# A change to a kernel

A Trainium2 kernel in raw Bass. Each change is traced through the code before it is run; then its result is given, and at the end why.

## The inputs

From the reference program:

~~~python
D_MODEL = 2048
BATCH = 1
SEQ = 256
DEPTH = 1
DEC_BATCH = 1
DEC_SEQ = 32
PAST_LEN = 256
CHUNK = 64
Q_BLOCK = 128
ROPE_THETA = 500000.0
EPS = 1e-6
A_HEADS = 8
A_KV_HEADS = 2
A_HEAD_DIM = 128
A_ROT = A_HEAD_DIM // 4
A_WIDTH = A_HEADS * A_HEAD_DIM
IDX_HEADS = 16
IDX_DIM = 64
IDX_ROT = IDX_DIM // 4
TOPK_MAX = 256
B_HEADS = 8
Q_LORA = 512
KV_LORA = 512
NOPE_DIM = 128
ROPE_DIM = 64
V_DIM = 128
B_WIDTH = B_HEADS * V_DIM
SPLIT_SIZES = (A_WIDTH, A_KV_HEADS * A_HEAD_DIM, A_KV_HEADS * A_HEAD_DIM, A_WIDTH,
               IDX_HEADS * IDX_DIM, IDX_DIM, IDX_HEADS,
               Q_LORA, KV_LORA, ROPE_DIM, B_WIDTH, 2 * D_MODEL)
PROJ_WIDTH = sum(SPLIT_SIZES)
kernel_name = 'dsa_mla_gated_hybrid_stream_step'
_drawn_inputs = setup_inputs
def setup_inputs(seed: int = 0) -> dict:
    key = jax.random.key(seed)
    ks = jax.random.split(key, 20)
    f32 = jnp.float32
    nrm = lambda k, shape, s: jax.random.normal(k, shape, f32) * s
    return {
        'x_prompt': nrm(ks[0], (BATCH, SEQ, D_MODEL), 1.0),
        'x_sample': nrm(ks[1], (DEC_BATCH, DEC_SEQ, D_MODEL), 1.0),
        'cache_a_k': nrm(ks[2], (DEPTH, DEC_BATCH, PAST_LEN, A_KV_HEADS, A_HEAD_DIM), 1.0),
        'cache_a_v': nrm(ks[3], (DEPTH, DEC_BATCH, PAST_LEN, A_KV_HEADS, A_HEAD_DIM), 1.0),
        'cache_idx_k': nrm(ks[4], (DEPTH, DEC_BATCH, PAST_LEN, IDX_DIM), 1.0),
        'cache_mla_ckv': nrm(ks[5], (DEPTH, DEC_BATCH, PAST_LEN, KV_LORA), 1.0),
        'cache_mla_krope': nrm(ks[6], (DEPTH, DEC_BATCH, PAST_LEN, ROPE_DIM), 1.0),
        'norm_g': 1.0 + nrm(ks[7], (DEPTH, D_MODEL), 0.01),
        'w_in': nrm(ks[8], (DEPTH, D_MODEL, PROJ_WIDTH), D_MODEL ** -0.5),
        'w_uq': nrm(ks[9], (DEPTH, Q_LORA, B_HEADS, NOPE_DIM + ROPE_DIM), Q_LORA ** -0.5),
        'q_norm_g': 1.0 + nrm(ks[10], (DEPTH, Q_LORA), 0.01),
        'kv_norm_g': 1.0 + nrm(ks[11], (DEPTH, KV_LORA), 0.01),
        'w_uk': nrm(ks[12], (DEPTH, KV_LORA, B_HEADS, NOPE_DIM), KV_LORA ** -0.5),
        'w_uv': nrm(ks[13], (DEPTH, KV_LORA, B_HEADS, V_DIM), KV_LORA ** -0.5),
        'w_o_a': nrm(ks[14], (DEPTH, A_WIDTH, D_MODEL), A_WIDTH ** -0.5),
        'w_o_b': nrm(ks[15], (DEPTH, B_WIDTH, D_MODEL), B_WIDTH ** -0.5),
        'w_out': nrm(ks[16], (DEPTH, D_MODEL, D_MODEL), D_MODEL ** -0.5),
        'final_g': 1.0 + nrm(ks[17], (D_MODEL,), 0.01),
    }
def setup_inputs(seed=0):
    import zlib
    import numpy as np
    out = dict(_drawn_inputs(seed))
    spreads = {}
    factors = {'cache_mla_krope': 3.687,
     'norm_g': 5.558,
     'q_norm_g': 8.0,
     'kv_norm_g': 5.511,
     'final_g': 5.651}
    for name, (base, spread) in spreads.items():
        noise = np.random.default_rng([zlib.crc32(name.encode()), seed]).standard_normal(out[name].shape)
        drawn = base * np.exp(spread * noise) if base else spread * noise
        out[name] = __import__('jax').numpy.asarray(drawn.astype(out[name].dtype))
    for name, factor in factors.items():
        out[name] = (out[name] * factor).astype(out[name].dtype)
    return out
~~~

## The kernel

This version passes the check below. Parts that the changes do not touch are left out, as marked.

~~~python
from contextlib import ExitStack
import numpy as np
import concourse.bass as bass
from concourse import mybir
F32 = mybir.dt.float32
F32R = mybir.dt.float32r
ALU = mybir.AluOpType
ACT = mybir.ActivationFunctionType
AX_X = mybir.AxisListType.X
P = 128
D_MODEL = 2048
SEQ, DEC, PAST = 256, 32, 256
NTOK = DEC + SEQ
NKEY = PAST + NTOK
# ... lines 15 to 17 left out
A_HEADS, A_KV, A_DIM = 8, 2, 128
GRP = A_HEADS // A_KV
IDX_HEADS, IDX_DIM = 16, 64
B_HEADS, NOPE, ROPE = 8, 128, 64
LORA = 512
KD = D_MODEL // P
KL = LORA // P
KH = KD // 2
# ... lines 26 to 28 left out
TAKEN = -3e38
A_SCALE = A_DIM ** -0.5
B_SCALE = (NOPE + ROPE) ** -0.5
COL_AQ, COL_AK, COL_AV, COL_AGATE, COL_IQ, COL_IK, COL_IW, COL_CQ, COL_CKV, COL_KR, COL_BGATE, COL_MG, PROJ = (
    0, 1024, 1280, 1536, 2560, 3584, 3648, 3664, 4176, 4688, 4752, 5776, 9872)
# ... lines 34 to 53 stand in the diff
    def add(self, ins):
        ins.then_inc(self.sem, 1)
# ... lines 56 to 60 left out
        self.it, self.per, self.start = it, per, self.n
    def leave(self, turns):
        assert self.n - self.start == self.per, (self.n - self.start, self.per)
        self.n, self.it = self.start + self.per * turns, None
def attention_units():
# ... lines 66 to 68 left out
        units += [("A", kind, h) for h in range(GRP * g, GRP * g + GRP) for kind in (1, 2)]
    for g in range(2):
# ... lines 71 to 76 stand in the diff
KEY_TILES = [[(0, P, 0), (P, P, 1), (2 * P, DEC, 2)], [(0, P, 3)], [(0, P, 3), (P, P, 4)]]
V_TILES = [0, P, NEW, PROMPT, PROMPT + P]
# ... lines 79 to 83 left out
def hybrid_layer(nc, d):
# ... lines 85 to 94 left out
    with ctx:
        def sem(name):
            return ctx.enter_context(nc.semaphore(name))
        def at(name, shape, offset, dtype=F32):
            t = nc.alloc_sbuf_tensor_at(name, shape, dtype, offset=offset)
            end = offset + 4 * int(np.prod(shape[1:]))
            assert end <= nc.sbuf_usable_end, (name, end)
            return t, end
        def row(start, *parts):
            made = []
            for name, shape, *dtype in parts:
                t, start = at(name, shape, start, *dtype)
# ... lines 107 to 160 stand in the diff
        raw_landed = [sem(f"raw_landed{i}") for i in range(RAW)]
        hi_done, lo_done, step_done = sem("hi_done"), sem("lo_done"), sem("step_done")
        pair_read, stage_used = sem("pair_read"), sem("stage_used")
        x_landed = [sem(f"x_landed{i}") for i in range(3)]
        consts_landed, past_landed, va_landed = sem("consts_landed"), sem("past_landed"), sem("va_landed")
        ckv_past_landed, res_landed, fg_landed = sem("ckv_past_landed"), sem("res_landed"), sem("fg_landed")
# ... lines 167 to 170 left out
        idx_ready, relu_done, idx_added = sem("idx_ready"), sem("relu_done"), sem("idx_added")
        lora_copied, sq_done, sumsq_ready, lat_var_done, lat_root_done, lat_normed = (
            sem(n) for n in ("lora_copied", "sq_done", "sumsq_ready", "lat_var_done", "lat_root_done", "lat_normed"))
# ... lines 174 to 179 stand in the diff
        pt_ready, pt_copied, o_ready, o_copied = (sem(n) for n in ("pt_ready", "pt_copied", "o_ready", "o_copied"))
        bias_done = sem("bias_done")
        uq_ready, uq_copied, q_roped = sem("uq_ready"), sem("uq_copied"), sem("q_roped")
        uk_ready, uk_copied, uv_ready, uv_copied = (sem(n) for n in ("uk_ready", "uk_copied", "uv_ready", "uv_copied"))
        gate_copied, gate_used, mg_exp, mg_done = (sem(n) for n in ("gate_copied", "gate_used", "mg_exp", "mg_done"))
        y_ready, y_read, m_done = sem("y_ready"), sem("y_read"), sem("m_done")
        hT_copied, ht_ready, h_added, h_squared, h_ready = (
# ... lines 187 to 189 left out
        kv_out, ckv_out, y_out = sem("kv_out"), sem("ckv_out"), sem("y_out")
        block = ctx.enter_context(nc.Block())
        def landed(step, it=0):
            return 16 * (step // RAW + 1) + (16 if step % RAW < 2 else 0) + 16 * it
        @block.sync
        def _(sp):
# ... lines 196 to 203 left out
            def load_w_in(group, turns, col):
                with sp.Fori(0, turns) as it:
                    for j in range(4):
                        load(steps_of(group) + j, w_in[:, KH * (j % 2):KH * (j % 2) + KH,
                                                       bass.ds(it * 512 + (col + 256 * (j // 2)), 256)], it)
            for half in range(2):
                dst = raw[:, half, :].rearrange("p (k n) -> p k n", k=KH)
                for m, col in enumerate((COL_IK, COL_KR)):
                    sp.dma_start(dst[:, :, m * P:(m + 1) * P],
                                 w_in[:, KH * half:KH * half + KH, col:col + P]).then_inc(raw_landed[half], 16)
            for j in range(8):
                col = COL_IQ + 256 * (j // 2)
# ... lines 216 to 228 stand in the diff
                for j in range(4):
                    w = (w_oa, w_ob)[j % 2]
                    load(STEP_Y + j, w[:, :, bass.ds(it * 512 + 256 * (j // 2), 256)], it)
            with sp.Fori(0, 4) as it:
# ... lines 233 to 240 stand in the diff
        @block.gpsimd
        def _(pool):
            pool.memset(ones[:], 1.0).then_inc(ones_set, 1)
# ... lines 244 to 278 left out
        def _(pe):
            def three(out, hi, lo, x_h, x_l, first, last):
                nc.tensor.matmul(out, hi, x_h, start=first, stop=False)
                nc.tensor.matmul(out, hi, x_l, start=False, stop=False)
                return nc.tensor.matmul(out, lo, x_h, start=False, stop=last)
# ... lines 284 to 298 stand in the diff
                for half in range(2):
                    half_group(steps_of(group) + half, group, half, x_hi, x_lo, it)
            def w_in_groups(group, turns):
                with pe.Fori(0, turns) as it:
                    for j in range(2):
                        w_in_group(group + j, it)
# ... lines 305 to 344 left out
            for u, (tt, heads) in enumerate(IDX_UNITS):
# ... lines 346 to 348 left out
                for i, h in enumerate(heads):
                    last = nc.tensor.matmul(ps[0:n, 4 + u % 4, i * nk:(i + 1) * nk], iq_t[:, h // 2, t0:t0 + n],
                                            ik_t[:, h % 2, k0:k0 + nk], start=True, stop=True)
                last.then_inc(idx_ready, 1)
# ... lines 353 to 358 stand in the diff
                    last = nc.tensor.matmul(ps[:, 4 + b, 0:NTOK], ones[:], sq_z[:, b, k, :],
                                            start=k == 0, stop=k == KL - 1)
                last.then_inc(sumsq_ready, 1)
            pe.wait_ge(ckv_past_landed, 16)
            for b in range(2):
                for k in range(2):
                    for t in range(2):
# ... lines 366 to 373 stand in the diff
                last.then_inc(tok_ready, 1)
# ... lines 375 to 389 left out
            def turn_probs(u):
# ... lines 391 to 396 stand in the diff
            def values(u):
# ... lines 398 to 400 left out
                    pe.wait_ge(o_copied, u)
# ... lines 402 to 407 stand in the diff
                            v = vb[0:nk, t, hh * P:(hh + 1) * P]
# ... lines 409 to 412 left out
                        last = nc.tensor.matmul(ps[:, 7, width * i:width * (i + 1)], v,
# ... lines 414 to 422 stand in the diff
                    if u > first:
# ... lines 424 to 433 stand in the diff
                hi, lo = weights(step, KL)
                for i in range(3):
# ... lines 436 to 438 left out
                    for k in range(KL):
                        cols = slice(i * P, (i + 1) * P)
# ... lines 441 to 463 left out
            for n in range(10):
# ... lines 465 to 479 left out
                if w == 4:
                    pe.wait_ge(uv_ready, n + 1)
                    pe.sem_inc(step_done, 1)
# ... lines 483 to 490 stand in the diff
                if isinstance(it, int) and group == 0:
                    pe.wait_ge(pair_read, G_END)
                else:
                    pe.wait_ge(y_read, 2 * group + b - 1 + 4 * it)
                hi, lo = weights(step, KH)
                for m in range(2):
                    for k in range(KH):
                        cols = slice(m * P, (m + 1) * P)
# ... lines 499 to 506 stand in the diff
                    branch_out(STEP_Y + j, j // 2, j % 2, it)
            def out_group(j, it=0):
                for half in range(2):
                    step = STEP_OUT + 2 * j + half
# ... lines 511 to 534 left out
        def _(act):
            def split_hi(step, it=0):
                act.wait_ge(raw_landed[step % RAW], landed(step, it))
                if step >= 2:
                    act.wait_ge(step_done, step - 1 + RAW * it)
                n = 1536 if STEP_UQ <= step < STEP_UK else 2048
                nc.scalar.copy(w_hi[:, step % 2, 0:n], raw[:, step % RAW, 0:n]).then_inc(hi_done, 1)
            def group_ready(group, it=0):
                act.wait_ge(step_done, steps_of(group) + 2 + RAW * it)
# ... lines 544 to 599 left out
            for u, (tt, heads) in enumerate(IDX_UNITS):
# ... lines 601 to 603 left out
                n, width = TOK[tt][1], KEYS[tt][1] * len(heads)
# ... lines 605 to 611 stand in the diff
                nc.scalar.copy(lat_tiles[:, 2 * (g - G_CQ):2 * (g - G_CQ) + 2, :], pair(g)).then_inc(pair_read, 1)
# ... lines 613 to 616 left out
            for b in range(2):
# ... lines 618 to 620 left out
                nc.scalar.copy(ckv_hi[:, 2 * b:2 * b + 2, 0:PAST],
# ... lines 622 to 631 stand in the diff
            def exponentials(u):
                branch, kind, _ = UNITS[u]
                nk = KEYS[kind][1]
# ... lines 635 to 640 stand in the diff
                                     accum_out=sum_p[:, u % 2:u % 2 + 1]).then_inc(p_ready, 1)
            def copy_turned(u):
                act.wait_ge(pt_ready, u + 1)
# ... lines 644 to 649 stand in the diff
                if full < len(tiles):
# ... lines 651 to 664 stand in the diff
                for i in range(3):
# ... lines 666 to 674 left out
            for h in range(B_HEADS):
                act.wait_ge(uk_ready, h + 1)
                nc.scalar.copy(kb_t[:, h, :].rearrange("p (a t) -> p a t", a=2),
                               ps[:, 2 * (h % 2):2 * (h % 2) + 2, 0:NKEY // 2]).then_inc(uk_copied, 1)
# ... lines 679 to 686 stand in the diff
            def merge_exp(group, it=0):
                group_ready(group, it)
                gate_stage_free(group, it)
                nc.scalar.activation(gate_e[:, group % 2, :, :], pair(group), ACT.Exp,
                                     scale=-1.0).then_inc(pair_read, 1)
            for half in range(2):
# ... lines 693 to 699 stand in the diff
                    merge_exp(G_MG + j - 1, it)
# ... lines 701 to 725 left out
            def to_h_stage(j):
# ... lines 727 to 729 left out
                nc.scalar.copy(h_stage[:, j % 2, :, :], pair(j)).then_inc(hT_copied, 1)
            def squares(j):
                act.wait_ge(h_added, j + 1)
# ... lines 733 to 739 stand in the diff
            act.wait_ge(m_done, 8)
# ... lines 741 to 748 left out
            squares(6)
# ... lines 750 to 755 stand in the diff
            def settled(ins):
                dve.wait_ge(dve_self, own.add(ins))
            def split_lo(step, it=0):
                dve.wait_ge(hi_done, step + 1 + RAW * it)
                n = 1536 if STEP_UQ <= step < STEP_UK else 2048
                nc.vector.tensor_tensor(w_lo[:, step % 2, 0:n], raw[:, step % RAW, 0:n],
                                        w_hi[:, step % 2, 0:n].bitcast(F32), ALU.subtract).then_inc(lo_done, 1)
            def refine(r, v, t):
                settled(nc.vector.tensor_tensor(t, r, r, ALU.mult))
                settled(nc.vector.tensor_tensor(t, t, v, ALU.mult))
                settled(nc.vector.tensor_scalar(t, t, -0.5, 1.5, ALU.mult, ALU.add))
                settled(nc.vector.tensor_tensor(r, r, t, ALU.mult))
            nc.vector.memset(ss[:], 1.0).then_inc(ss_cleared, 1)
            dve.wait_ge(ss_done, 3)
# ... lines 770 to 776 stand in the diff
            split_lo(0)
# ... lines 778 to 836 left out
            for u, (tt, heads) in enumerate(IDX_UNITS):
                dve.wait_ge(relu_done, u + 1)
                n, nk = TOK[tt][1], KEYS[tt][1]
                for i, h in enumerate(heads):
# ... lines 841 to 845 left out
                    else:
                        ins = nc.vector.scalar_tensor_tensor(out=s, in0=r, scalar=w, in1=s, op0=ALU.mult, op1=ALU.add)
# ... lines 848 to 858 left out
            def selection(tt):
                n, nk = TOK[tt][1], KEYS[tt][1]
                w = work[0:n, tt, 0:nk]
                settled(nc.vector.tensor_tensor(w, w, score[0:n, tt, 0:nk], ALU.not_equal))
# ... lines 863 to 869 stand in the diff
                    take_eight(tt, r)
# ... lines 871 to 878 left out
            for b in range(2):
                dve.wait_ge(past_lat_hi, b + 1)
                cols = slice(2 * b, 2 * b + 2)
                nc.vector.tensor_tensor(ckv_lo[:, cols, 0:PAST], ps[:, 6 + b, :].rearrange("p (k t) -> p k t", k=2),
                                        ckv_hi[:, cols, 0:PAST].bitcast(F32), ALU.subtract).then_inc(past_lat_lo, 1)
# ... lines 884 to 889 stand in the diff
                                                   scalar=lora_g[:, b, k:k + 1], in1=lat_r[:, b, :], op0=ALU.mult,
                                                   op1=ALU.mult).then_inc(lat_normed, 1)
            dve.wait_ge(lat_normed, 2 * KL)
            dve.wait_ge(lat_hi, 1)
            nc.vector.tensor_tensor(cq_lo[:], lora_z[:, 0, :, :], cq_hi[:].bitcast(F32), ALU.subtract).then_inc(lat_lo, 1)
# ... lines 895 to 900 stand in the diff
                dve.wait_ge(scores_ready, u + 1)
                if branch == "A":
                    nc.vector.tensor_tensor_reduce(out=masked[:, i, 0:nk], in0=ps[:, bank, 0:nk], in1=work[:, kind, 0:nk],
                                                   scale=1.0, scalar=TAKEN, op0=ALU.add, op1=ALU.max,
# ... lines 905 to 910 left out
                nc.vector.tensor_scalar(neg_mx[:, i:i + 1], mx[:, i:i + 1], -(A_SCALE if branch == "A" else B_SCALE),
# ... lines 912 to 917 stand in the diff
                                        ALU.mult).then_inc(pn_ready, 1)
            def copy_out(u):
                branch, kind, h = UNITS[u]
                t0, n = TOK[kind]
# ... lines 922 to 925 left out
                                                ps[:, 7, 0:P].rearrange("p (h t) -> p h t", h=4))
# ... lines 927 to 942 stand in the diff
            shape = [P, 4, NTOK]
# ... lines 944 to 949 left out
            dve.wait_ge(ckv_out, 48)
            for n in range(10):
                dve.wait_ge(uv_ready, n + 1)
# ... lines 953 to 977 stand in the diff
            def gated(group, it=0):
                dve.wait_ge(pair_read, group + 1 + 2 * it)
# ... lines 980 to 1030 left out
            split_lo(STEP_OUT)
            merge_b(7)
# ... lines 1033 to 1063 stand in the diff
    for kind, (width, rot) in enumerate(((A_DIM, A_DIM // 4), (IDX_DIM, IDX_DIM // 4), (ROPE, ROPE))):
        half = rot // 2
# ... lines 1066 to 1105 left out
~~~

## The check

Each version is built for the chip and then run in the instruction-level simulator with its race detector on. The run must end, and the outputs must be finite and agree with the reference within bounds. A version can fail by a data race, a semaphore race, a deadlock, NaN or inf, wrong values, a read of memory that it has not written, or a refusal by the build. The simulator fills memory that was never written with NaN and refuses most reads of bytes that still belong to an earlier tile. The race detector takes semaphore waits and drains, with what follows from them, as order. Queue order serves between TensorE's matmuls and transposes, except in the row-tile case below; on another engine it does not order a compute instruction's write after an earlier compute instruction's read, whatever the distance. It also counts as data races, when nothing orders them, two engines on one PSUM bank and 32-partition quadrant, reads included; two matmuls from different row tiles of one tiling mode into one bank and quadrant; and two Pool instructions in which different Q7 cores both read or both write the same 16 partitions, the cores being counted from each operand's start partition. A wait on an engine's compute instruction covers its earlier compute instructions. Most reads of SBUF or PSUM bytes last written under another tensor's name are refused, padding included.

## Change 1, to the kernel above

~~~diff
--- before.py
+++ after.py
@@ -34,20 +34,25 @@
 TOK = [(0, DEC), (DEC, P), (DEC + P, P)]
 NEW = PAST
 PROMPT = PAST + DEC
+DVE_LAST, ACT_LAST = (1, 0), 2
 RAW = 4
-G_SMALL, G_IQ, G_AQ, G_AK, G_AV, G_CQ, G_MG, G_GATE, G_END = 0, 1, 5, 9, 10, 11, 15, 31, 39
+G_SMALL, G_IQ, G_AQ, G_AK, G_AV, G_CQ, G_FILL_A, G_FILL_B, G_MG, G_GATE, G_END = 0, 1, 5, 9, 10, 11, 15, 19, 23, 31, 39
 STEP_CQ = 2 * G_CQ
-STEP_UQ = 2 * G_MG
+STEP_FILL_A = 2 * G_FILL_A
+STEP_UQ = 2 * G_FILL_B
 STEP_UK = STEP_UQ + 4
 STEP_UV = STEP_UK + 2
-STEP_MG = STEP_UV + 2
-STEP_GATE = STEP_MG + 32
+STEP_FILL_B = STEP_UV + 2
+LATE = STEP_FILL_B - STEP_UQ
+STEP_MG = STEP_FILL_B + 8
+STEP_GATE = STEP_MG + 16
 STEP_Y = STEP_GATE + 16
 STEP_OUT = STEP_Y + 16
-STEP_END = STEP_OUT + 16
-LATE = STEP_MG - STEP_UQ
 def steps_of(group):
-    return 2 * group + (LATE if group >= G_MG else 0)
+    return 2 * group + (LATE if group >= G_FILL_B else 0)
+def merge_tile(group):
+    return {G_FILL_A: 8, G_FILL_B: 0, G_MG: 16}[max(g for g in (G_FILL_A, G_FILL_B, G_MG) if g <= group)] \
+        + 2 * (group - max(g for g in (G_FILL_A, G_FILL_B, G_MG) if g <= group))
 class Tally:
     def __init__(self, sem):
         self.sem, self.n, self.it, self.per = sem, 0, None, 0
@@ -71,6 +76,10 @@
         units.append(("B", 0, g))
         units += [("B", kind, h) for h in range(4 * g, 4 * g + 4) for kind in (1, 2)]
     return units
+PIECES = 16
+def pieces(turn, turns, filled):
+    left = PIECES - filled
+    return range(filled + turn * left // turns, filled + (turn + 1) * left // turns) if turn >= 0 else ()
 UNITS = attention_units()
 N_A = sum(u[0] == "A" for u in UNITS)
 KEYS = [(0, PAST + DEC), (PROMPT, P), (PROMPT, 2 * P)]
@@ -107,54 +116,60 @@
                 start = -(-start // 32) * 32
                 made.append(t)
             return (*made, start)
-        (x_hi, x_lo, raw, w_hi, w_lo, ident, ones, rope_tab, norm_g, lora_g, ss, var, root, rstd, newton,
+        (x_hi, x_lo, raw, w_hi, w_lo, ident, ones, rope_tab, norm_g, lora_g, ss, var, root, rstd,
          mx, neg_mx, sum_p, inv_p, o_base) = row(
             -(-nc.sbuf_base // 64) * 64,
             ("x_hi", [P, KD, NTOK], F32R), ("x_lo", [P, KD, NTOK], F32R), ("raw", [P, RAW, 2048]),
             ("w_hi", [P, 2, 2048], F32R), ("w_lo", [P, 2, 2048], F32R), ("ident_sb", [P, P]), ("ones", [P, P]),
             ("rope_sb", [P, 6, NTOK]), ("norm_g_sb", [P, KD]), ("lora_g", [P, 2, KL]), ("ss", [P, 4]),
-            ("var", [P, 4]), ("root", [P, 4]), ("rstd", [P, 4]), ("newton", [P, 4]), ("mx", [P, 2]),
+            ("var", [P, 4]), ("root", [P, 4]), ("rstd", [P, 4]), ("mx", [P, 2]),
             ("neg_mx", [P, 2]), ("sum_p", [P, 2]), ("inv_p", [P, 2]))
         o_t, arena = at("o_t", [P, 16, NTOK], o_base)
         sq_z, lat_var, lat_r, lat_t, _ = row(
             o_base, ("sq_z", [P, 2, KL, NTOK]), ("lat_var", [P, 2, NTOK]), ("lat_r", [P, 2, NTOK]),
             ("lat_t", [P, 2, NTOK]))
-        final_g, h_stage, h_sq, h_ss, _ = row(
-            o_base, ("final_g_sb", [P, D_MODEL]), ("h_stage", [P, 2, 2, NTOK]), ("h_sq", [P, 256]),
-            ("h_ss", [P, 3, 8]))
-        kr_t, probs, masked, probs_t, r1 = row(
-            arena, ("kr_t", [P, 2, NKEY]), ("probs", [P, 2, PAST + DEC]), ("masked", [P, 2, PAST + DEC]),
-            ("probs_t", [P, 2, 3, P]))
-        ckv_past, score, s_end = row(arena + 8 * NKEY, ("ckv_past", [P, 2, LORA]), ("score", [P, 3, PAST + DEC]))
-        assert s_end <= r1
-        (aq_t, ka_t, va_past, kv_tok, work, iw_tok, top8, ik_tok, kr_tok, r4) = row(
-            r1, ("aq_t", [P, 8, NTOK]), ("ka_t", [P, A_KV, NKEY]), ("va_past", [P, 2, 256]),
-            ("kv_tok", [P, 3, 512]), ("work", [P, 3, PAST + DEC]),
+        og_lo, _ = at("og_lo", [P, 16, NTOK], o_base, F32R)
+        at_x = arena + 8 * NKEY
+        at_f = at_x + 18432
+        at_y = at_f + 32 * NTOK
+        at_v = at_y + 32 * NTOK + 32 * NKEY + 16 * NTOK
+        kr_t, _ = at("kr_t", [P, 2, NKEY], arena)
+        x_tok, _ = at("x_tok", [P, 3, D_MODEL], at_y)
+        x_sq, _ = at("x_sq", [P, 2, D_MODEL], at_x)
+        probs_a, masked, probs_ta, aq_t, ka_t, va_past, kv_tok, work, at_l = row(
+            at_y, ("probs_a", [P, 2, PAST + DEC]), ("masked", [P, 2, PAST + DEC]), ("probs_ta", [P, 2, 3, P]),
+            ("aq_t", [P, 8, NTOK]), ("ka_t", [P, A_KV, NKEY]), ("va_past", [P, 2, 256]), ("kv_tok", [P, 3, 512]),
+            ("work", [P, 3, PAST + DEC]))
+        cq_hi, cq_lo, ckv_tok, iw_tok, top8, ik_tok, kr_tok, _ = row(
+            at_l, ("cq_hi", [P, KL, NTOK], F32R), ("cq_lo", [P, KL, NTOK], F32R), ("ckv_tok", [P, 3, LORA]),
             ("iw_tok", [P, 3, IDX_HEADS]), ("top8", [P, 2, 8]), ("ik_tok", [P, 3, P]), ("kr_tok", [P, 3, ROPE]))
-        iq_t, r5 = at("iq_t", [P, 8, NTOK], r4)
-        lora_z, _ = at("lora_z", [P, 2, KL, NTOK], r4)
-        (z_stage, z_shuf, z_cos, ik_t, ik_z, kr_swap, relu_ring, k_past, idx_past, kr_past, _) = row(
-            r5, ("z_stage", [P, 2, 2, NTOK]), ("z_shuf", [P, 2, NTOK]), ("z_cos", [P, 2, NTOK]),
-            ("ik_t", [P, 2, NKEY]), ("ik_z", [P, NTOK]), ("kr_swap", [P, NTOK]), ("relu_ring", [P, 4, 512]),
-            ("k_past", [P, 2, 256]), ("idx_past", [P, 2, 2 * IDX_DIM]), ("kr_past", [P, 2, 2 * ROPE]))
-        cq_hi, cq_lo, ckv_tok, r6 = row(
-            r5, ("cq_hi", [P, KL, NTOK], F32R), ("cq_lo", [P, KL, NTOK], F32R), ("ckv_tok", [P, 3, LORA]))
-        qr_z, vb, v_end = row(r4, ("qr_z", [P, 4, NTOK]), ("vb", [P, 5, 1024]))
+        ckv_past, score, s_end = row(at_y, ("ckv_past", [P, 2, LORA]), ("score", [P, 3, PAST + DEC]))
+        relu_ring, _ = at("relu_ring", [P, 4, 512], at_l)
+        k_past, idx_past, kr_past, _ = row(
+            at_l + 32 * NTOK, ("k_past", [P, 2, 256]), ("idx_past", [P, 2, 2 * IDX_DIM]), ("kr_past", [P, 2, 2 * ROPE]))
+        iq_t, _ = at("iq_t", [P, 8, NTOK], at_f)
+        lora_z, _ = at("lora_z", [P, 2, KL, NTOK], at_f)
+        z_stage, z_shuf, z_cos, ik_t, ik_z, kr_swap, _ = row(
+            at_x, ("z_stage", [P, 2, 2, NTOK]), ("z_shuf", [P, 2, NTOK]), ("z_cos", [P, 2, NTOK]),
+            ("ik_t", [P, 2, NKEY]), ("ik_z", [P, NTOK]), ("kr_swap", [P, NTOK]))
+        ckv_hi, ckv_lo, _ = row(at_x, ("ckv_hi", [P, KL, NKEY], F32R), ("ckv_lo", [P, KL, NKEY], F32R))
+        probs_b, probs_tb, p_end = row(at_x, ("probs_b", [P, 2, PAST + DEC]), ("probs_tb", [P, 2, 3, P]))
+        assert p_end <= at_f - 32 * NTOK
+        qn_t, kb_t, qr_z, v_start = row(
+            at_y, ("qn_t", [P, 8, NTOK]), ("kb_t", [P, B_HEADS, NKEY]), ("qr_z", [P, 4, NTOK]))
+        assert v_start == at_v
         qr_t = qr_z
-        qr_swap, _ = at("qr_swap", [P, 4, NTOK], r4 + 16 * NTOK)
-        ckv_hi, ckv_lo, _ = row(
-            max(r6, v_end), ("ckv_hi", [P, KL, NKEY], F32R), ("ckv_lo", [P, KL, NKEY], F32R))
-        qn_t, kb_t, b1 = row(r1, ("qn_t", [P, 8, NTOK]), ("kb_t", [P, B_HEADS, NKEY]))
-        assert b1 <= r4
-        merge_g, og_hi, og_lo, gate_e, gate_x, _ = row(
-            arena, ("merge_g", [P, 32, NTOK]), ("og_hi", [P, 16, NTOK], F32R), ("og_lo", [P, 16, NTOK], F32R),
-            ("gate_e", [P, 2, 2, NTOK]), ("gate_x", [P, 2, 2, NTOK]))
-        y_a, _ = at("y_a", [P, 2, NTOK], o_base)
-        y_b, _ = at("y_b", [P, 2, NTOK], o_base + 8 * NTOK)
+        vb, _ = at("vb", [P, 5, 1024], at_v)
+        qr_swap, _ = at("qr_swap", [P, 4, NTOK], at_l + 32 * NTOK)
+        merge_g, _ = at("merge_g", [P, 32, NTOK], at_f - 32 * NTOK)
+        og_hi, gate_e, gate_x, y_a, y_b, _ = row(
+            at_y + 64 * NTOK, ("og_hi", [P, 16, NTOK], F32R), ("gate_e", [P, 2, 2, NTOK]),
+            ("gate_x", [P, 2, 2, NTOK]), ("y_a", [P, 2, NTOK]), ("y_b", [P, 2, NTOK]))
         m_hi, m_lo = x_hi, x_lo
-        x_tok, _ = at("x_tok", [P, 3, D_MODEL], r1)
-        x_sq, _ = at("x_sq", [P, 2, D_MODEL], r4)
-        h_tok, _ = at("h_tok", [P, 3, D_MODEL], arena)
+        h_tok, _ = at("h_tok", [P, 3, D_MODEL], at_f - 32 * NTOK)
+        final_g, h_stage, h_sum, h_sq, h_ss, _ = row(
+            at_y + 64 * NTOK, ("final_g_sb", [P, D_MODEL]), ("h_stage", [P, 2, 2, NTOK]),
+            ("h_sum", [P, 2, 3, 256]), ("h_sq", [P, 256]), ("h_ss", [P, 3, 8]))
         ps = ctx.enter_context(nc.psum_tensor("ps", [P, 8, 512], F32))
         def pair(n):
             return ps[:, 2 * (n % 2):2 * (n % 2) + 2, 0:NTOK]
@@ -174,6 +189,7 @@
         lat_hi, lat_lo, past_lat_ready, past_lat_hi, past_lat_lo, tok_ready, tok_copied = (
             sem(n) for n in ("lat_hi", "lat_lo", "past_lat_ready", "past_lat_hi", "past_lat_lo", "tok_ready",
                              "tok_copied"))
+        h_weighted, h_rstd, h_ready_act = sem("h_weighted"), sem("h_rstd"), sem("h_ready_act")
         ones_set, ss_cleared, h_cleared = sem("ones_set"), sem("ss_cleared"), sem("h_cleared")
         scores_ready, scores_read, neg_ready, p_ready, pn_ready = (
             sem(n) for n in ("scores_ready", "scores_read", "neg_ready", "p_ready", "pn_ready"))
@@ -216,13 +232,15 @@
                 load(steps_of(G_IQ) + j, w_in[:, KH * (j % 2):KH * (j % 2) + KH, col:col + 256])
             load_w_in(G_AQ, 3, COL_AQ)
             load_w_in(G_CQ, 2, COL_CQ)
+            load_w_in(G_FILL_A, 2, COL_MG + P * merge_tile(G_FILL_A))
             for j in range(4):
                 load(STEP_UQ + j, w_uq[:, :, 384 * j:384 * j + 384], part=slice(0, 4 * 384))
             for j in range(2):
                 load(STEP_UK + j, w_uk[:, :, 512 * j:512 * j + 512])
             for j in range(2):
                 load(STEP_UV + j, w_uv[:, :, 512 * j:512 * j + 512])
-            load_w_in(G_MG, 8, COL_MG)
+            load_w_in(G_FILL_B, 2, COL_MG + P * merge_tile(G_FILL_B))
+            load_w_in(G_MG, 4, COL_MG + P * merge_tile(G_MG))
             load_w_in(G_GATE, 2, COL_AGATE)
             load_w_in(G_GATE + 4, 2, COL_BGATE)
             with sp.Fori(0, 4) as it:
@@ -233,8 +251,12 @@
                 for j in range(4):
                     load(STEP_OUT + j, w_out[:, KH * (j % 2):KH * (j % 2) + KH,
                                              bass.ds(it * 512 + 256 * (j // 2), 256)], it)
-            for tt, (t0, n) in enumerate(TOK):
-                sp.wait_ge(h_ready, tt + 1)
+            for i, tt in enumerate((*DVE_LAST, ACT_LAST)):
+                (t0, n) = TOK[tt]
+                if tt == ACT_LAST:
+                    sp.wait_ge(h_ready_act, 1)
+                else:
+                    sp.wait_ge(h_ready, i + 1)
                 dst = d["y_sample"] if tt == 0 else d["y_prompt"][t0 - DEC:t0 - DEC + n, :]
                 sp.dma_start(dst, h_tok[0:n, tt, :]).then_inc(y_out, 16)
             sp.wait_ge(y_out, 48)
@@ -284,15 +306,26 @@
             def weights(step, k):
                 cols = 1536 if STEP_UQ <= step < STEP_UK else 2048
                 return [w[:, step % 2, 0:cols].rearrange("p (k n) -> p k n", k=k) for w in (w_hi, w_lo)]
+            def half_tile(step, group, half, m, x_h, x_l):
+                hi, lo = weights(step, KH)
+                cols = slice(m * P, (m + 1) * P)
+                for k in range(KH):
+                    last = three(pair(group)[:, m, :], hi[:, k, cols], lo[:, k, cols], x_h[:, KH * half + k, :],
+                                 x_l[:, KH * half + k, :], half == 0 and k == 0, half == 1 and k == KH - 1)
+                return last
             def half_group(step, group, half, x_h, x_l, it=0):
                 pe.wait_ge(lo_done, step + 1 + RAW * it)
-                hi, lo = weights(step, KH)
-                for m in range(2):
-                    for k in range(KH):
-                        cols = slice(m * P, (m + 1) * P)
-                        last = three(pair(group)[:, m, :], hi[:, k, cols], lo[:, k, cols], x_h[:, KH * half + k, :],
-                                     x_l[:, KH * half + k, :], half == 0 and k == 0, half == 1 and k == KH - 1)
-                last.then_inc(step_done, 1)
+                half_tile(step, group, half, 0, x_h, x_l)
+                half_tile(step, group, half, 1, x_h, x_l).then_inc(step_done, 1)
+            def fill(first_group, i):
+                group, half, m = first_group + i // 4, i // 2 % 2, i % 2
+                if i % 4 == 0:
+                    pe.wait_ge(pair_read, group - 1)
+                if m == 0:
+                    pe.wait_ge(lo_done, steps_of(group) + half + 1)
+                last = half_tile(steps_of(group) + half, group, half, m, x_hi, x_lo)
+                if m == 1:
+                    last.then_inc(step_done, 1)
             def w_in_group(group, it=0):
                 if group >= 2:
                     pe.wait_ge(pair_read, group - 1 + 2 * it)
@@ -353,6 +386,7 @@
             w_in_groups(G_CQ, 2)
             pe.wait_ge(ones_set, 1)
             pe.wait_ge(relu_done, len(IDX_UNITS))
+            fill(G_FILL_A, 0)
             for b in range(2):
                 pe.wait_ge(sq_done, b + 1)
                 for k in range(KL):
@@ -366,8 +400,10 @@
                         last = nc.tensor.transpose(ps[:, 6 + b, (2 * k + t) * P:(2 * k + t + 1) * P],
                                                    ckv_past[:, t, (2 * b + k) * P:(2 * b + k + 1) * P], ident[:])
                 last.then_inc(past_lat_ready, 1)
+            for i in range(1, 4):
+                fill(G_FILL_A, i)
             pe.wait_ge(lat_normed, 2 * KL)
-            pe.wait_ge(past_lat_lo, 1)
+            pe.wait_ge(past_lat_lo, 2)
             for tt, (t0, n) in enumerate(TOK):
                 for k in range(KL):
                     last = nc.tensor.transpose(ps[0:n, 4 + tt, k * P:(k + 1) * P], lora_z[:, 1, k, t0:t0 + n], ident[:])
@@ -391,6 +427,7 @@
                 pe.wait_ge(pn_ready, u + 1)
                 if u >= 1:
                     pe.wait_ge(pt_copied, u)
+                probs = (probs_a, probs_b)[u >= N_A]
                 for j, (off, nk, _) in enumerate(KEY_TILES[UNITS[u][1]]):
                     last = nc.tensor.transpose(ps[0:nk, 6, j * P:(j + 1) * P], probs[:, u % 2, off:off + nk], ident[:])
                 last.then_inc(pt_ready, 1)
@@ -402,6 +439,7 @@
                 tiles = KEY_TILES[kind]
                 heads = range(4 * h, 4 * h + 4) if branch == "B" and kind == 0 else [h]
                 width = P // len(heads)
+                probs_t = (probs_ta, probs_tb)[u >= N_A]
                 for i, hh in enumerate(heads):
                     for j, (_, nk, t) in enumerate(tiles):
                         if branch == "B":
@@ -414,9 +452,11 @@
                                                 probs_t[0:nk, u % 2, j, width * i:width * (i + 1)],
                                                 start=j == 0, stop=j == len(tiles) - 1)
                 last.then_inc(o_ready, 1)
-            def attention(first, end):
+            def attention(first, end, group, filled):
                 scores(first)
                 for u in range(first, end):
+                    for i in pieces(u - first, end - first, filled):
+                        fill(group, i)
                     if u + 1 < end:
                         scores(u + 1)
                     turn_probs(u)
@@ -424,10 +464,10 @@
                         values(u - 1)
                 values(end - 1)
             pe.wait_ge(tok_copied, 3)
-            pe.wait_ge(past_lat_lo, 2)
             pe.wait_ge(va_landed, 16)
-            attention(0, N_A)
-            pe.wait_ge(pair_read, G_MG)
+            attention(0, N_A, G_FILL_A, 4)
+            pe.wait_ge(lat_lo, 2)
+            pe.wait_ge(pair_read, G_FILL_B)
             for j in range(4):
                 step = STEP_UQ + j
                 pe.wait_ge(lo_done, step + 1)
@@ -483,8 +523,8 @@
             pe.wait_ge(q_roped, 1)
             pe.wait_ge(uk_copied, B_HEADS)
             pe.wait_ge(uv_copied, 10)
-            attention(N_A, len(UNITS))
-            w_in_groups(G_MG, 8)
+            attention(N_A, len(UNITS), G_FILL_B, 0)
+            w_in_groups(G_MG, 4)
             w_in_groups(G_GATE, 4)
             def branch_out(step, group, b, it=0):
                 pe.wait_ge(lo_done, step + 1 + RAW * it)
@@ -499,8 +539,9 @@
                         last = three(ps[:, 2 * b + m, 0:NTOK], hi[:, k, cols], lo[:, k, cols], og_hi[:, 8 * b + k, :],
                                      og_lo[:, 8 * b + k, :], k == 0, k == KH - 1)
                 last.then_inc(step_done, 1)
-            pe.wait_ge(gate_used, G_END - G_MG)
             for j in range(4):
+                if j < 2:
+                    pe.wait_ge(gate_used, G_END - G_MG - 4 * (1 - j))
                 branch_out(STEP_Y + j, j // 2, j % 2)
             with pe.Fori(0, 3) as it:
                 for j in range(4, 8):
@@ -605,7 +646,7 @@
                 nc.scalar.activation(relu_ring[0:n, u % 4, 0:width], ps[0:n, 4 + u % 4, 0:width], ACT.Relu,
                                      scale=IDX_DIM ** -0.5).then_inc(relu_done, 1)
             lat_tiles = lora_z[:].rearrange("p b k t -> p (b k) t")
-            for g in range(G_CQ, G_MG):
+            for g in range(G_CQ, G_FILL_A):
                 for half in range(2):
                     split_hi(2 * g + 2 + half)
                 group_ready(g)
@@ -622,10 +663,12 @@
                                ps[:, 6 + b, :].rearrange("p (k t) -> p k t", k=2)).then_inc(past_lat_hi, 1)
             act.wait_ge(lat_var_done, 1)
             nc.scalar.activation(lat_t[:], lat_var[:], ACT.Sqrt).then_inc(lat_root_done, 1)
+            split_hi(STEP_FILL_A + 2)
             act.wait_ge(lat_normed, KL)
             nc.scalar.copy(cq_hi[:], lora_z[:, 0, :, :]).then_inc(lat_hi, 1)
             act.wait_ge(lat_normed, 2 * KL)
             nc.scalar.copy(ckv_hi[:, :, NEW:NKEY], lora_z[:, 1, :, :]).then_inc(lat_hi, 1)
+            split_hi(STEP_FILL_A + 3)
             for tt, (_, n) in enumerate(TOK):
                 act.wait_ge(tok_ready, tt + 1)
                 nc.scalar.copy(ckv_tok[0:n, tt, :], ps[0:n, 4 + tt, :]).then_inc(tok_copied, 1)
@@ -635,6 +678,7 @@
                 act.wait_ge(neg_ready, u + 1)
                 if u >= 2:
                     act.wait_ge(pt_ready, u - 1)
+                probs = (probs_a, probs_b)[u >= N_A]
                 src = masked[:, u % 2, 0:nk] if branch == "A" else ps[:, 4 + u % 2, 0:nk]
                 nc.scalar.activation(probs[:, u % 2, 0:nk], src, ACT.Exp, bias=neg_mx[:, u % 2:u % 2 + 1],
                                      scale=A_SCALE if branch == "A" else B_SCALE,
@@ -644,6 +688,7 @@
                 if u >= 2:
                     act.wait_ge(o_ready, u - 1)
                 tiles = KEY_TILES[UNITS[u][1]]
+                probs_t = (probs_ta, probs_tb)[u >= N_A]
                 full = sum(nk == P for _, nk, _ in tiles)
                 last = nc.scalar.copy(probs_t[:, u % 2, 0:full, :],
                                       ps[:, 6, 0:full * P].rearrange("p (j q) -> p j q", j=full))
@@ -651,14 +696,30 @@
                     nk = tiles[full][1]
                     last = nc.scalar.copy(probs_t[0:nk, u % 2, full, :], ps[0:nk, 6, full * P:(full + 1) * P])
                 last.then_inc(pt_copied, 1)
-            def attention(first, end):
+            def fill_exp(group):
+                group_ready(group)
+                t = merge_tile(group)
+                nc.scalar.activation(merge_g[:, t:t + 2, :], pair(group), ACT.Exp, scale=-1.0).then_inc(pair_read, 1)
+            def after(group, i):
+                if i % 2 == 1:
+                    split_hi(steps_of(group) + i // 2 + 2)
+                if i % 4 == 3:
+                    fill_exp(group + i // 4)
+            def attention(first, end, group, filled):
                 exponentials(first)
                 for u in range(first, end):
+                    for i in pieces(u - first - 1, end - first, filled):
+                        after(group, i)
+                    copy_turned(u)
                     if u + 1 < end:
                         exponentials(u + 1)
-                    copy_turned(u)
-            attention(0, N_A)
+                for i in pieces(end - first - 1, end - first, filled):
+                    after(group, i)
+            act.wait_ge(lat_lo, 2)
+            fill_exp(G_FILL_A)
+            attention(0, N_A, G_FILL_A, 4)
             act.wait_ge(kv_out, 12 * 16)
+            act.wait_ge(ckv_out, 48)
             act.wait_ge(o_ready, N_A)
             for j in range(4):
                 split_hi(STEP_UQ + 2 + j)
@@ -679,8 +740,9 @@
                 if h % 4 == 3:
                     split_hi(STEP_UV + h // 4)
             for half in range(2):
-                split_hi(STEP_MG + half)
-            attention(N_A, len(UNITS))
+                split_hi(STEP_FILL_B + half)
+            act.wait_ge(uv_ready, 10)
+            attention(N_A, len(UNITS), G_FILL_B, 0)
             def gate_stage_free(group, it):
                 if not (isinstance(it, int) and group < G_MG + 2):
                     act.wait_ge(gate_used, group - G_MG - 1 + 2 * it)
@@ -693,7 +755,7 @@
                 split_hi(STEP_MG + 2 + half)
             act.wait_ge(o_copied, len(UNITS))
             merge_exp(G_MG)
-            with act.Fori(0, 7) as it:
+            with act.Fori(0, 3) as it:
                 for j in range(2, 4):
                     for half in range(2):
                         split_hi(STEP_MG + 2 * j + half, it)
@@ -733,7 +795,7 @@
                 for tt, (_, n) in enumerate(TOK):
                     if j + tt:
                         act.wait_ge(h_squared, 3 * j + tt)
-                    nc.scalar.activation(h_sq[0:n, :], h_tok[0:n, tt, 256 * j:256 * j + 256], ACT.Square,
+                    nc.scalar.activation(h_sq[0:n, :], h_sum[0:n, j % 2, tt, :], ACT.Square,
                                          accum_out=h_ss[0:n, tt, j:j + 1]).then_inc(h_squared, 1)
             for half in range(2):
                 split_hi(STEP_OUT + half)
@@ -750,6 +812,11 @@
             squares(7)
             act.wait_ge(h_var_done, 1)
             nc.scalar.activation(root[:, 0:3], var[:, 0:3], ACT.Sqrt).then_inc(h_root_done, 1)
+            act.wait_ge(h_rstd, 1)
+            act.wait_ge(h_weighted, 1)
+            n = TOK[ACT_LAST][1]
+            nc.scalar.activation(h_tok[0:n, ACT_LAST, :], h_tok[0:n, ACT_LAST, :], ACT.Copy,
+                                 scale=rstd[0:n, ACT_LAST:ACT_LAST + 1]).then_inc(h_ready_act, 1)
         @block.vector
         def _(dve):
             own = Tally(dve_self)
@@ -770,7 +837,7 @@
             nc.vector.tensor_scalar(var[:, 0:3], ss[:, 0:3], 1.0 / D_MODEL, EPS, ALU.mult, ALU.add).then_inc(var_done, 1)
             dve.wait_ge(root_done, 1)
             settled(nc.vector.reciprocal(rstd[:, 0:3], root[:, 0:3]))
-            refine(rstd[:, 0:3], var[:, 0:3], newton[:, 0:3])
+            refine(rstd[:, 0:3], var[:, 0:3], root[:, 0:3])
             for tt, (_, n) in enumerate(TOK):
                 nc.vector.tensor_scalar(x_tok[0:n, tt, :], x_tok[0:n, tt, :], rstd[0:n, tt:tt + 1], None,
                                         ALU.mult).then_inc(xn_done, 1)
@@ -863,7 +930,7 @@
                 settled(nc.vector.tensor_scalar(w, w, -1.0, -NEG, ALU.add, ALU.mult))
             rounds = [(1, r) for r in range(TOPK_PROMPT // 8)] + [(2, r) for r in range(TOPK_PROMPT // 8)] \
                 + [(0, r) for r in range(TOPK_SAMPLE // 8)]
-            n_steps = STEP_UQ - STEP_CQ
+            n_steps = STEP_FILL_A - STEP_CQ
             for i in range(n_steps):
                 split_lo(STEP_CQ + 2 + i)
                 for tt, r in rounds[i * len(rounds) // n_steps:(i + 1) * len(rounds) // n_steps]:
@@ -884,6 +951,7 @@
             dve.wait_ge(lat_root_done, 1)
             settled(nc.vector.reciprocal(lat_r[:], lat_t[:]))
             refine(lat_r[:], lat_var[:], lat_t[:])
+            split_lo(STEP_FILL_A + 2)
             for b in range(2):
                 for k in range(KL):
                     nc.vector.scalar_tensor_tensor(out=lora_z[:, b, k, :], in0=lora_z[:, b, k, :],
@@ -895,6 +963,7 @@
             dve.wait_ge(lat_hi, 2)
             nc.vector.tensor_tensor(ckv_lo[:, :, NEW:NKEY], lora_z[:, 1, :, :], ckv_hi[:, :, NEW:NKEY].bitcast(F32),
                                     ALU.subtract).then_inc(lat_lo, 1)
+            split_lo(STEP_FILL_A + 3)
             def row_max(u):
                 branch, kind, _ = UNITS[u]
                 nk, bank, i = KEYS[kind][1], 4 + u % 2, u % 2
@@ -912,6 +981,7 @@
                                         None, ALU.mult).then_inc(neg_ready, 1)
             def normalise(u):
                 nk, i = KEYS[UNITS[u][1]][1], u % 2
+                probs = (probs_a, probs_b)[u >= N_A]
                 dve.wait_ge(p_ready, u + 1)
                 settled(nc.vector.reciprocal(inv_p[:, i:i + 1], sum_p[:, i:i + 1]))
                 nc.vector.tensor_scalar(probs[:, i, 0:nk], probs[:, i, 0:nk], inv_p[:, i:i + 1], None,
@@ -927,16 +997,35 @@
                 else:
                     ins = nc.vector.tensor_copy(o_t[:, base + h, t0:t0 + n], ps[:, 7, 0:P])
                 ins.then_inc(o_copied, 1)
-            def attention(first, end):
+            def fill_sigmoid(group):
+                dve.wait_ge(pair_read, group + 1)
+                t = merge_tile(group)
+                g = merge_g[:, t:t + 2, :]
+                settled(nc.vector.tensor_scalar(g, g, 1.0, None, ALU.add))
+                settled(nc.vector.reciprocal(g, g))
+            def attention(first, end, group, filled):
                 row_max(first)
                 for u in range(first, end):
+                    normalise(u)
+                    before = [i for i in pieces(u - first - 1, end - first, filled)]
+                    for i in before:
+                        if i % 2 == 1:
+                            split_lo(steps_of(group) + i // 2 + 2)
                     if u + 1 < end:
                         row_max(u + 1)
-                    normalise(u)
                     if u > first:
                         copy_out(u - 1)
+                    for i in before:
+                        if i % 4 == 3:
+                            fill_sigmoid(group + i // 4)
                 copy_out(end - 1)
-            attention(0, N_A)
+                for i in pieces(end - first - 1, end - first, filled):
+                    if i % 2 == 1:
+                        split_lo(steps_of(group) + i // 2 + 2)
+                    if i % 4 == 3:
+                        fill_sigmoid(group + i // 4)
+            fill_sigmoid(G_FILL_A)
+            attention(0, N_A, G_FILL_A, 4)
             for j in range(2, 5):
                 split_lo(STEP_UQ + j)
             dve.wait_ge(uq_copied, 12)
@@ -953,25 +1042,25 @@
                 nc.vector.tensor_copy(vb[:, n % 5, 512 * (n // 5):512 * (n // 5) + 512], ps[:, n % 4, :])\
                     .then_inc(uv_copied, 1)
             for half in range(2):
-                split_lo(STEP_MG + half)
-            attention(N_A, len(UNITS))
+                split_lo(STEP_FILL_B + half)
+            attention(N_A, len(UNITS), G_FILL_B, 0)
             def merge_sigmoid(group, it=0):
                 dve.wait_ge(pair_read, group + 1 + 2 * it)
                 e = gate_e[:, group % 2, :, :]
                 settled(nc.vector.tensor_scalar(e, e, 1.0, None, ALU.add))
                 settled(nc.vector.reciprocal(e, e))
-                nc.vector.tensor_copy(merge_g[:, bass.ds(it * 4 + 2 * (group - G_MG), 2), :], e)\
+                nc.vector.tensor_copy(merge_g[:, bass.ds(it * 4 + merge_tile(group), 2), :], e)\
                     .then_inc(gate_used, 1)
             for half in range(2):
                 split_lo(STEP_MG + 2 + half)
             merge_sigmoid(G_MG)
-            with dve.Fori(0, 7) as it:
+            with dve.Fori(0, 3) as it:
                 own.enter(it, 4)
                 for j in range(2, 4):
                     for half in range(2):
                         split_lo(STEP_MG + 2 * j + half, it)
                     merge_sigmoid(G_MG + j - 1, it)
-            own.leave(7)
+            own.leave(3)
             for half in range(2):
                 split_lo(STEP_GATE + half)
             merge_sigmoid(G_GATE - 1)
@@ -1033,31 +1122,42 @@
             split_lo(STEP_OUT + 1)
             def add_residual(j):
                 dve.wait_ge(ht_ready, j + 1)
+                if j >= 2:
+                    dve.wait_ge(h_squared, 3 * (j - 1))
+                cols = slice(256 * j, 256 * j + 256)
                 for tt, (_, n) in enumerate(TOK):
-                    h = h_tok[0:n, tt, 256 * j:256 * j + 256]
-                    last = nc.vector.tensor_tensor(h, h, ps[0:n, 4 + tt, 0:256], ALU.add)
+                    last = nc.vector.tensor_tensor(h_sum[0:n, j % 2, tt, :], h_tok[0:n, tt, cols],
+                                                   ps[0:n, 4 + tt, 0:256], ALU.add)
                 last.then_inc(h_added, 1)
+                dve.wait_ge(h_added, j + 1)
+                for tt, (_, n) in enumerate(TOK):
+                    last = nc.vector.tensor_tensor(h_tok[0:n, tt, cols], h_sum[0:n, j % 2, tt, :],
+                                                   final_g[0:n, cols], ALU.mult)
+                return last
             for half in range(2):
                 split_lo(STEP_OUT + 2 + half)
             nc.vector.memset(h_ss[:], 1.0).then_inc(h_cleared, 1)
             dve.wait_ge(res_landed, 48)
+            dve.wait_ge(fg_landed, 16)
             for j in range(2, 8):
                 for half in range(2):
                     split_lo(STEP_OUT + 2 * j + half)
                 add_residual(j - 2)
             add_residual(6)
-            add_residual(7)
+            add_residual(7).then_inc(h_weighted, 1)
             dve.wait_ge(h_squared, 24)
             settled(nc.vector.tensor_reduce(ss[:, 0:3], h_ss[:], AX_X, ALU.add))
             nc.vector.tensor_scalar(var[:, 0:3], ss[:, 0:3], 1.0 / D_MODEL, EPS, ALU.mult, ALU.add)\
                 .then_inc(h_var_done, 1)
             dve.wait_ge(h_root_done, 1)
             settled(nc.vector.reciprocal(rstd[:, 0:3], root[:, 0:3]))
-            refine(rstd[:, 0:3], var[:, 0:3], newton[:, 0:3])
-            dve.wait_ge(fg_landed, 16)
-            for tt, (_, n) in enumerate(TOK):
-                nc.vector.scalar_tensor_tensor(out=h_tok[0:n, tt, :], in0=h_tok[0:n, tt, :], scalar=rstd[0:n, tt:tt + 1],
-                                               in1=final_g[0:n, :], op0=ALU.mult, op1=ALU.mult).then_inc(h_ready, 1)
+            refine(rstd[:, 0:3], var[:, 0:3], root[:, 0:3])
+            nc.vector.sem_inc(h_rstd, 1)
+            dve.wait_ge(h_weighted, 1)
+            for i, tt in enumerate(DVE_LAST):
+                n = TOK[tt][1]
+                nc.vector.tensor_scalar(h_tok[0:n, tt, :], h_tok[0:n, tt, :], rstd[0:n, tt:tt + 1], None, ALU.mult)\
+                    .then_inc(h_ready, 1)
 def rope_tables():
     pos = np.concatenate([PAST + np.arange(DEC), np.arange(SEQ)]).astype(np.float32)
     tables = np.zeros((6, P, NTOK), np.float32)
~~~

### Trace

1. Hunks, in order.
- Constants: G_FILL_A=15, G_FILL_B=19, G_MG=23, new steps, `merge_tile`, `pieces`.
- SBUF: `newton` dropped; probs split into a/b; nearly every tensor moved; `og_lo` over `o_t`; new `h_sum`.
- Semaphores: `h_weighted`, `h_rstd`, `h_ready_act`.
- SP: w_in loads re-cut; output order 1, 0, 2.
- PE: `half_tile`, `fill` in banks 0-3 during attention; waits on `past_lat_lo`, `lat_lo`, `pair_read`, `gate_used` changed.
- ACT: `fill_exp`, `after`, `copy_turned` before the next `exponentials`, waits on `ckv_out` and `uv_ready`, final scaling of tile 2.
- DVE: `fill_sigmoid`, `normalise` before the next `row_max`, residual into `h_sum`, product with `final_g` early.

2. Do the step numbers agree? STEP_FILL_A=30, UQ=38, UK=42, UV=44, FILL_B=46, LATE=8, MG=54, GATE=70, Y=86, OUT=102. `steps_of(19)`=46, `steps_of(23)`=54, `steps_of(31)`=70. All match. UQ, FILL_B and MG are 2 mod 4, and the ring formula `landed` holds, since each of these steps is one load and each loop turn takes RAW steps. Columns: FILL_A starts at tile 8 with 2 turns of 512, FILL_B at tile 0 with 2, MG at tile 16 with 4. That is 32 tiles, each once.

3. Space, because the margin is small, from the rounded base. The fixed row is 18432*2+32768+16384*2+512*2+6912+64+32+128+128 = 110688. Then arena=129120, at_x=133472, at_f=151904, at_y=161120, at_v=192352, and `vb` ends at 212832. at_l=194016, its row ends at 211936, and `y_b` ends at 211808. Usable space by the Trainium skill's SBUF page is about 208 KiB, 212992, which leaves 160 bytes for the base. The base is not printed; dropping the 32-byte `newton` is consistent with a measured fit. This stays a small risk.

4. Do the merge tiles hit live data? `merge_g` starts at 142688. Tiles 8-15 are 151904..161120, exactly `lora_z`. ACT does `act.wait_ge(lat_lo, 2)` before `fill_exp`, after its own `tok_ready` waits, so DVE and PE reads are over; the DVE subtraction waited on `lat_hi`, which covers ACT's reads. Tiles 0-7 are 142688..151904 over `ckv_lo` (142176..150880). `act.wait_ge(uv_ready, 10)` follows the last PE read. `probs_tb` ends at 138848, below them. Tiles 16-31 are 161120..179552, over `qn_t` and `kb_t`, written after `o_copied` is complete. Closed.

5. Weight ring in attention A. N_A is 18 (one packed unit and eight others per group). `pieces(turn,18,4)`: turn 0 empty, turn 1 i=4, turn 2 i=5, turn 4 i=6, turn 5 i=7, turn 7 i=8. Before it, ACT splits 30 and 31 in the CQ loop; `split_hi(32)` waits for step_done 31, given by fill 1; `split_hi(33)` waits for 32, given by fill 3, ahead of PE's `lat_normed` wait. In the loop, i=5 gives split 34, i=7 gives 35, i=15 gives 39. PE i=8 at turn 7 needs lo_done 35; ACT and DVE split 34 at turn 3. Fill i=12 needs pair_read 17, given by `after(7)` at turn 6. No cycle. The run ends with pair_read 19, which `pe.wait_ge(pair_read, G_FILL_B)` wants, and UQ steps 38 and 39 split at 1536 columns.

6. Attention B: i=0 at turn 1, i=1 at turn 2, i=4 at turn 5. i=4 needs step 48, split by `after(1)` at turn 3, and pair_read 19, already met. The last piece, 15, splits step 55=STEP_MG+1, and the next code starts at STEP_MG+2. Counts close on all three engines.

7. Can the swapped order lock? PE issues `scores(u+1)` before `turn_probs(u)`. DVE `normalise(u)` needs p_ready u+1; ACT `copy_turned(u)` needs pt_ready from pn_ready; then `row_max(u+1)` feeds `exponentials(u+1)`. A DVE split of a piece of turn u-1 needs ACT at turn u, which needs the landed load and PE's fill before `scores(u)`. No cycle. Slots of `masked`, `neg_mx` and `sum_p` are reused after p_ready of the older unit.

8. PSUM: fills use banks 0-3, attention 4-7. Token transposes use banks 4, 5, 6; `pe.wait_ge(past_lat_lo, 2)` ends the DVE reads of 6 and 7 first. Fill B starts in banks 2,3 after `uv_copied` 10. Each m has its own bank, so `start` in one tile clears nothing of the other.

9. Earlier writes at at_x: `ckv_hi` now lies over `z_stage`. ACT writes after `past_lat_ready`, which PE gives after `fill(G_FILL_A, 0)` waited for lo_done 31, a DVE instruction behind all the rope work. Closed. `ckv_past` now lies in `x_tok`, and `ik_t` in `x_sq`; neither did before. Their load and any padding write are left out. `va_past` already had to wait for `x_tok`, and `ckv_past` has its own semaphore beside it, which fits a late load but does not prove it. Open risk.

10. B operands: `kb_t` covers `kv_tok`, guarded by kv_out 192. `qr_swap` at 203232 covers `ckv_tok` (203232..209376), guarded by ACT's new `ckv_out` wait. `vb` covers `cq_hi` and `cq_lo`, dead once UV has been computed.

11. Gates: eight merge and eight gate groups give gate_used 16. PE waits for 12 before branch A and 16 before branch B. `og_lo` on `o_t` keeps the tile index, so a tile is overwritten only by its own result; the body is left out. DVE's loop keeps two settled instructions per merge, four per turn, 3 turns.

12. Tail: `add_residual(j)` writes `h_sum` slot j%2 after h_squared 3*(j-1), squares j-2 done. It waits on h_added before overwriting `h_tok`. `h_sum` is 192352..198496, clear of `h_stage`. `h_rstd` follows a settled refine, whose scratch `root` was read by the settled reciprocal. ACT scales tile 2 and DVE tiles 1 and 0, after `h_weighted`; SP waits 1, 2 and `h_ready_act` accordingly. The algebra h*g*rstd is unchanged. The [P,1] scale on a Copy activation is the operand form the Trainium skill's ScalarE page gives.

13. No fault is established in the printed lines. The riskiest visible new access is the merge tiles written over `lora_z`, closed by `act.wait_ge(lat_lo, 2)`. What remains is the unprinted early writes to `ckv_past` and `ik_t`, where a data race would be met first, and the 160-byte margin. The forecast is a pass.

Verdict before the run: it passes the check (chance of passing: 70 in 100).

### Result

The version passed the check.

## Why change 1 passed

A near version failed with a data race:

~~~text
RaceCondition: Single-core race (core 0)
WRITE(qr_swap_113) without proper synchronization with prior op READ(ckv_tok_86) that updates ckv_out to 16, but this WRITE only waited on ckv_out >= 0. The prior op is SDMA packets on SWDGE queue 0 (qPoolDynamic) engines 0,1,2,3,4,5,6,7,8,9,10,11,12,13,14,15 (#24 on engine 0).
Prior Instruction I-576 :  PL DMACopy wait:S[tok_copied]>=3 out=[dt.float32@out_new_ckv_sample_set:[[512, 32], [1, 512]]] in=[dt.float32@ckv_tok_86_set:[[1536, 32], [1, 512]]] queue=qPoolDynamic mode=Copy oob_is_err=True cce_op=AluOpType.bypass single_packet=False ant_dge_precooked=False  update:S[ckv_out]+=16
[cut]
~~~

From that version to this one:

~~~diff
--- before.py
+++ after.py
@@ -720,4 +720,5 @@
             attention(0, N_A, G_FILL_A, 4)
             act.wait_ge(kv_out, 12 * 16)
+            act.wait_ge(ckv_out, 48)
             act.wait_ge(o_ready, N_A)
             for j in range(4):
~~~

The easiest place to break is the move into branch B. `qr_swap` now starts at `at_l + 32 * NTOK`, byte 203232, and occupies 4608 bytes. `ckv_tok` starts at the same byte and occupies 6144. In the old layout `qr_swap` stood at `r4 + 16 * NTOK` and `ckv_tok` at `r5 + 32 * NTOK`, with `r5` 32 * NTOK bytes above `r4`. They were apart, so no wait on the output DMA was needed for this pair.

`ckv_tok` is sent to DRAM by Pool-queue DMAs, and the full count of such a DMA's semaphore shows its completion (the Trainium skill's DMA page). The near version lacked `act.wait_ge(ckv_out, 48)`. The message names the pair: a write of `qr_swap` against a DMA read of `ckv_tok`, with `ckv_out` waited only to 0.

In this version ACT waits for 48, three DMAs of 16, before `split_hi(STEP_UQ + 2 + j)`, and its later work follows that wait. The message's writer is cut off, so the exact chain to it is likely, not shown. DVE's `dve.wait_ge(ckv_out, 48)` comes before the `vb` copies, later than the `uq_copied` work, and the near run shows that it did not order this write.

Rule: a compute instruction's write over a DMA's source has to be ordered after that DMA, and a wait for the DMA's full count does it; it comes from the skill page and the message.

On a chip. No chip run of this version is shown, and a pass in the simulator leaves that open.

The trace in hindsight. The forecast was right. Step 10 decided it, with `ckv_tok` (203232..209376) under `qr_swap` and "guarded by ACT's new `ckv_out` wait".

Step 10 has three false parts. "`qr_swap` at 203232 covers `ckv_tok`": `qr_swap` ends at 207840, and the last 1536 bytes of `ckv_tok` lie under `vb`. "`kb_t` covers `kv_tok`": `kb_t` ends at 187744 and `kv_tok` at 190560; `qr_z` takes the rest. "dead once UV has been computed": `vb` is written while UV runs, and the `cq` pair is last needed for the UQ projection. Step 7 names the wrong guard for `sum_p`: DVE reads it in `normalise`, after `p_ready`, so `p_ready` does not free its slot. ACT's `act.wait_ge(pt_ready, u - 1)` does, because PE gives `pt_ready` only after waiting for `pn_ready`.

The pass settles the doubts in steps 3 and 9 for the simulator: the layout fits, and the early writes to `ckv_past` and `ik_t` are ordered. Both rested on unprinted values or lines, as did the `og_lo` reuse in step 11.

To carry over. When a layout change moves a tensor onto the source of an output DMA, check that its first writer follows a wait for that DMA's full semaphore count; a wait placed for a later overlap on another engine may come too late.
